# A change to a kernel

A Trainium2 kernel in Tile. Each change is traced through the code before it is run; then its result is given, and at the end why.

## The inputs

From the reference program:

~~~python
D_MODEL = 1024
BATCH = 1
SEQ = 256
DEPTH = 2
GRID_W = 64
CTX_LEN = 256
HEAD_DIM = 64
NA_HEADS = 8
NA_WIDTH = NA_HEADS * HEAD_DIM
NA_WIN_ROWS = 8
NA_WIN_COLS = 16
NA_QBLOCK_COLS = 16
NA_KBLOCK_COLS = 2 * NA_WIN_COLS
LRU_WIDTH = D_MODEL // 2
LRU_BLOCKS = 8
LRU_BLOCK = LRU_WIDTH // LRU_BLOCKS
LRU_CONV_W = 4
LRU_C = 8.0
MIX_WIDTH = NA_WIDTH + LRU_WIDTH
MIX_IN_WIDTH = 3 * NA_WIDTH + 2 * LRU_WIDTH
FNET_GROUPS = 4
N_EXPERTS = 16
N_EXPERT_GROUPS = 4
EXPERTS_PER_GROUP = N_EXPERTS // N_EXPERT_GROUPS
TOP_K = 2
D_FF_EXPERT = 512
N_EVEN_LAYERS = (DEPTH + 1) // 2
N_ODD_LAYERS = DEPTH // 2
RMS_EPS = 1e-6
MASK_VALUE = -1e30
kernel_name = "hybrid_na_rglru_fnet_grouped_moe"
~~~

The reference program's inputs, by name, type and shape:

~~~text
x: float32 [1, 256, 1024]
c: float32 [1, 1024]
ctx: float32 [1, 256, 1024]
c_ctx: float32 [1024]
ada_w: float32 [2, 1024, 6144]
ada_b: float32 [2, 6144]
norm_mix: float32 [2, 1024]
norm_ffn: float32 [2, 1024]
mix_w_in: float32 [1, 1024, 2560]
mix_w_out: float32 [1, 1024, 1024]
na_q_norm: float32 [1, 64]
na_k_norm: float32 [1, 64]
na_rpb: float32 [1, 8, 15, 31]
lru_conv_w: float32 [1, 4, 512]
lru_conv_b: float32 [1, 512]
lru_gate_r_w: float32 [1, 2, 8, 64, 64]
lru_gate_r_b: float32 [1, 2, 512]
lru_gate_i_w: float32 [1, 2, 8, 64, 64]
lru_gate_i_b: float32 [1, 2, 512]
lru_lambda: float32 [1, 2, 512]
fnet_w_out: float32 [1, 1024, 1024]
router_w: float32 [1024, 16]
router_bias: float32 [16]
moe_w_gate: float32 [2, 16, 1024, 512]
moe_w_up: float32 [2, 16, 1024, 512]
moe_w_down: float32 [2, 16, 512, 1024]
~~~

## The kernel

This version passes the check below. Parts that the changes do not touch are left out, as marked.

~~~python
from collections import deque
from contextlib import ExitStack, nullcontext
import concourse.bass as bass
import concourse.tile as tile
from concourse import mybir
from concourse._compat import with_exitstack
F32 = mybir.dt.float32
F32R = mybir.dt.float32r
BF16 = mybir.dt.bfloat16
I32 = mybir.dt.int32
AF = mybir.ActivationFunctionType
ALU = mybir.AluOpType
AX = mybir.AxisListType
D = 1024
T = 256
NH = 8
NE = 16
CAP = 64
EPS = 1e-6
NEG = 1e30
NSLOT = 16
PRI = 50
LOW = 60
ADA = [(0, 4), (0, 5), (0, 6), (0, 7), (0, 8), (0, 9), (1, 0), (1, 2), (1, 1), (1, 3), (1, 6)]
ON_PE = (2, 3, 9)
# ... lines 26 to 28 left out
ORDER = 'aaQBaaGaaaVpoaaaa'
EK = 'vgvgvggv'
EQ = 'vggvggvv'
EG = 'gggggvgv'
EV = 'vgvvggvv'
EO = 'vvvgvggvvgvvgvvg'
EF = 'vvggggvggvvggvgg'
W_K = ('31130222', '00133332', '03020224')
W_Q = ('01113011', '11312604')
W_G = ('32333144', '30245330')
W_V = ('32302246', '10113150')
W_A = ('0004010431', '0120140124')
W_P = '12462755'
HALVES = (0, 512, 1024)
CUTS = (0, 256, 512, 768, 1024)
class Chunk:
    def __init__(self, stream, name, src, by_cols=False):
        self.stream = stream
        self.name = name
        self.by_cols = by_cols
        self.src = [src[i] for i in range(2)]
        self.n = src.shape[2]
    def part(self, i):
        return self.stream.where[self.name, i][1]
    def ready(self, i):
        return (self.name, i) in self.stream.where
    def __getitem__(self, index):
        _, k, *cols = index
        if self.by_cols:
            c, = cols
            i, n = c.start // 512, c.start // 512 * 512
            return self.part(i)[:, k, c.start - n:c.stop - n]
        i, k = divmod(k, self.n)
        return self.part(i)[(slice(None), k, *cols)]
    def done(self, i):
        self.stream.give(self.keep(i))
    def used(self, k):
        if (k + 1) % self.n == 0:
            self.done(k // self.n)
    def keep(self, i):
        return self.stream.where.pop((self.name, i))[0]
class Stream:
    def __init__(self, nc, pool, n):
        self.nc = nc
        self.pool = pool
        self.free = deque(range(n))
        self.items = deque()
        self.where = {}
        self.chunks = {}
    def chunk(self, name, *spec):
        self.chunks[name] = Chunk(self, name, *spec)
        return self.chunks[name]
    def add(self, items):
        for it in items:
            self.items.extend([(it, 0), (it, 1)] if isinstance(it, Chunk) else [it])
    def tile(self, s, name, dt=F32):
        return self.pool.tile([128, 2048], dt, tag=f"slot{s}", name=name)
    def alloc(self, chunk, i):
        s = self.free.popleft()
        self.where[chunk.name, i] = s, self.tile(s, f"slot{s}").rearrange("p (k f) -> p k f", k=chunk.n)
    def pump(self):
        while self.items:
            c, i, *cols = self.items[0]
            if not isinstance(c, Chunk):
                self.nc.sync.dma_start(out=c, in_=i)
            elif c.ready(i) or self.free:
                if not c.ready(i):
                    self.alloc(c, i)
                sl = (slice(None), slice(None), *cols)
                self.nc.sync.dma_start(out=c.part(i)[sl], in_=c.src[i][sl])
            else:
                break
            self.items.popleft()
    def get(self, name):
        return self.chunks[name]
    def take(self):
        return self.free.popleft()
    def give(self, s):
        self.free.append(s)
        self.pump()
# ... lines 109 to 130 left out
):
    nc = tc.nc
    ve, ac, te, gp = nc.vector, nc.scalar, nc.tensor, nc.gpsimd
    ENG = {"v": ve, "g": gp}
    const = ctx.enter_context(tc.tile_pool(name="const", bufs=1))
    slots = ctx.enter_context(tc.tile_pool(name="slots", bufs=1))
    data = ctx.enter_context(tc.tile_pool(name="data", bufs=1))
    tiny = ctx.enter_context(tc.tile_pool(name="tiny", bufs=1))
    ps = ctx.enter_context(tc.tile_pool(name="ps", bufs=4, space=bass.MemoryType.PSUM))
    def acc(name="acc"):
        return ps.tile([128, 512], F32, tag="acc", name=name)
    def wps(name="w"):
        return ps.tile([128, 512], F32, tag="w", name=name, bufs=3)
    def gps(name="g"):
        return ps.tile([128, 512], F32, tag="g", name=name, bufs=1)
    def buf(name, tag, size, bufs):
        return data.tile([128, size], F32, tag=tag, name=name, bufs=bufs)
    def t8k(name):
        return buf(name, "t8k", 2048, 2)
    def t4k(name):
        return buf(name, "t4k", 1024, 4)
    def t2k(name):
        return buf(name, "t2k", 520, 4)
    def t1k(name):
        return buf(name, "t1k", 256, 2)
    def a8(name, shape):
        return data.tile(shape, F32, tag="a8", name=name)
    def b8(name, shape):
        return data.tile(shape, F32, tag="b8", name=name)
    def tn(shape, name, dt=F32, bufs=1):
        return tiny.tile(shape, dt, tag=name, name=name, bufs=bufs)
    st = Stream(nc, slots, NSLOT)
    def ada_item(l, j):
        return st.chunk(("a", l, j), ada_w[l, j])
    def win_item(i):
        return st.chunk(("win", i), w_in[i])
    def exp_items(l):
# ... lines 168 to 171 left out
        for n, p in order:
            pair = [st.chunk((n, l, e), {"g": moe_g, "u": moe_u, "d": moe_d}[n][l, e], n == "d")
                    for e in (2 * p, 2 * p + 1)]
            if (l, n, p) == (1, "d", 7):
                r += [(c, a // 512, slice(a % 512, a % 512 + b - a)) for a, b in zip(CUTS, CUTS[1:]) for c in pair]
            else:
                r += [(c, i) for i in range(2) for c in pair]
        return r
    WQ, WK, WV, WXB, WGB = range(5)
    s_h = [st.take() for _ in range(4)]
    smA = data.tile([94, 128], F32, tag="t1k", name="smA", bufs=2)
    smB = data.tile([96, 128], F32, tag="t1k", name="smB", bufs=2)
    cst = const.tile([128, 352], F32, name="cst")
    rw = const.tile([128, 8, 32], F32, name="rw")
    rb = const.tile([128, NE], F32, name="rb")
# ... lines 187 to 194 left out
    xt = data.tile([128, 2, D], F32, tag="x", name="xt")
# ... lines 196 to 202 left out
    def load_ada(ks):
        c = slice(ks[0] % 4 * 128, ks[-1] % 4 * 128 + 128)
        for j in (ks[0] // 4, 2 + ks[0] // 4):
            for i in range(2):
                nc.sync.dma_start(out=a_s[j].part(i)[:, :, c], in_=a_s[j].src[i][:, :, c])
    def load_wx(k):
        i, k = divmod(k, 4)
        nc.sync.dma_start(out=Wx.part(i)[:, k:k + 2], in_=Wx.src[i][:, k:k + 2])
# ... lines 211 to 222 left out
    cols = const.tile([128, 190], F32, name="cols")
# ... lines 224 to 237 left out
    sc32 = const.tile([128, 8, 32], F32, name="sc32")
    gp.memset(sc32, 0.0)
    ac.activation(sc32[:, :, 0:2], cols[:, 0:16].rearrange("p (k s) -> p k s", s=2), AF.Silu)
    qn8 = const.tile([128, 1], F32, name="qn8")
    ve.tensor_scalar(qn8, qn, 0.125, None, op0=ALU.mult)
    eps = const.tile([128, 1], F32, name="eps")
    ve.memset(eps, EPS)
    junk = const.tile([128, 1], F32, name="junk")
    cnt = const.tile([128, 2, 128], BF16, name="cnt")
    before = t1k("before")[:, 0:128]
# ... lines 248 to 250 left out
    modc = [const.tile([128, 48], F32, name=f"modc{l}") for l in range(2)]
    modx = const.tile([128, 16], F32, name="modx")
    a_col = {}
    def table(f, dep):
        return ac.activation(junk, dep, f, scale=0.0, bias=eps)
    def ada_te(l, parts, with_ctx=False, ps_=gps, after=None, used=None):
# ... lines 257 to 264 left out
        r = t1k("gvr")
        with tc.issue_after(after.ins) if after else nullcontext():
            ac.activation(r[0:m, 0:128], p[0:m, 0:128], AF.Copy)
        te.transpose(p[:, 128:128 + m], r[0:m, 0:128], ident[0:m, 0:m])
        def finish():
            q = 0
            while q < len(parts):
                o, n = parts[q][2], 1
                while q + n < len(parts) and parts[q + n][2] == o + n:
                    n += 1
                for first, dst in ((128, modc[l]), (129, modx))[:2 if with_ctx else 1]:
                    e = first + 32 * (q + n - 1) + 1
                    ve.tensor_tensor(dst[:, o:o + n], p[:, first + 32 * q:e:32], ada_b[l][:, o:o + n], op=ALU.add)
                q += n
        return finish
    def ada_pe(l, j, ps_=gps, after=None):
        W = st.get(("a", l, j))
        return ada_te(l, [(W, q * 128, 4 * j + q) for q in range(4)], ps_=ps_, after=after, used=W.used)
    def ada_step(l, j):
        while not st.get(("a", l, j)).ready(1):
            yield
        finish = ada_pe(l, j)
        yield
        finish()
        yield
    def ada_ve(l, j):
        W = st.get(("a", l, j))
        while not W.ready(0):
            yield
        r = buf("gva", "gva", 512, 1)
        with tc.high_priority(-LOW):
            ve.tensor_scalar(r, W[:, 0], sc32[:, 0, 0:1], None, op0=ALU.mult)
        yield
        for k in range(1, 8):
            while k == 4 and not W.ready(1):
                yield
            with tc.high_priority(-LOW):
                ve.scalar_tensor_tensor(r, W[:, k], sc32[:, k, 0:1], r, op0=ALU.mult, op1=ALU.add)
            W.used(k)
# ... lines 304 to 311 left out
    def split(dst_h, src, dst_l, eng):
        ac.activation(dst_h, src, AF.Copy)
        eng.tensor_tensor(dst_l, src, dst_h.bitcast(F32), op=ALU.subtract)
    def split_w(W, eng=gp):
        t = t4k("wp").bitcast(F32R)
        h, lo = t[:, 0:512], t[:, 512:1024]
        with tc.high_priority(PRI):
            split(h, W, lo, eng)
        return h, lo
    def mm3(p, lhs, rhs, start, stop):
        te.matmul(out=p, lhsT=lhs[0], rhs=rhs[0], start=start, stop=False)
        te.matmul(out=p, lhsT=lhs[0], rhs=rhs[1], start=False, stop=False)
        te.matmul(out=p, lhsT=lhs[1], rhs=rhs[0], start=False, stop=stop)
    def scale_col(name, mod, o, gain, s=slice(0, 8)):
        if name not in a_col:
            a_col[name] = const.tile([128, 8], F32, name=name)
        ve.scalar_tensor_tensor(a_col[name][:, s], mod[:, o + s.start:o + s.stop], 1.0, gain[:, s],
                                op0=ALU.add, op1=ALU.mult)
        return a_col[name]
    def gate_rows(l, o):
        dg = t4k("dg")
        dv = dg.rearrange("p (k c) -> p k c", k=8)
        gp.tensor_tensor(dv, ident[:, None, :].to_broadcast([128, 8, 128]),
                         modc[l][:, o:o + 8, None].to_broadcast([128, 8, 128]), op=ALU.mult)
        g = data.tile([128, D], F32, tag="gate", name="gate")
        for h in range(2):
            p = wps("gb")
            te.matmul(out=p, lhsT=ones, rhs=dg[:, h * 512:(h + 1) * 512], start=True, stop=True)
            ac.activation(g[:, h * 512:(h + 1) * 512], p, AF.Copy)
        return g
    def rms_scale(src, dst, tb):
        ss = tn([128, 1], "ss", bufs=2)
        jk = t2k("jk")[:, 0:512].bitcast(BF16)
        ac.activation(jk, src[:, tb], AF.Square, accum_out=ss)
        rs = tn([128, 1], "rs", bufs=2)
        ac.activation(rs, ss, AF.Sqrt, scale=1.0 / D, bias=eps)
        ve.reciprocal(rs, rs)
        return ve.tensor_scalar(dst[:, tb], src[:, tb], rs, None, op0=ALU.mult)
    class Task:
        def __init__(self, *gens):
            self.gens = deque(gens)
        def __call__(self, n=1):
            while n > 0 and self.gens:
                if next(self.gens[0], self) is self:
                    self.gens.popleft()
                else:
                    n -= 1
            return not self.gens
    neg = tn([128, 8], "sp0")
    ve.tensor_scalar(neg, lam, -1.0, 0.0, op0=ALU.mult, op1=ALU.max)
    z = tn([128, 8], "sp1")
    def softplus_exp():
        ac.activation(z, lam, AF.Abs)
        ac.activation(z, z, AF.Exp, scale=-1.0)
    table(AF.Sqrt, sc32[:, 0, 0:1])
    spm8 = const.tile([128, 8], F32, name="spm8")
    sp4 = const.tile([128, 8], F32, name="sp4c")
# ... lines 369 to 385 left out
    h4 = [st.tile(s, "h", F32R).rearrange("p (k t) -> p k t", k=4) for s in s_h]
# ... lines 387 to 393 left out
    def transposed(k):
        p = wps("tp")
        for i in range(4):
            src = xn if i < 2 else xc
            te.transpose(p[:, i * 128:(i + 1) * 128], src[:, i % 2, k * 128:(k + 1) * 128], ident)
        return p
# ... lines 400 to 412 left out
    def rows(p, w, nt, k):
        for t in range(nt):
            c = slice(t * 128, (t + 1) * 128)
            mm3(p[t], (hH[k][:, c], hL[k][:, c]), w, k == 0, k == 7)
    def channels(p, w, n, k):
        for b in range(4):
            c = slice(b * 128, (b + 1) * 128)
            first, last = (True, True) if n == 512 else (b % 2 == 0, b % 2 == 1)
            mm3(p[b], (w[0][:, c], w[1][:, c]), (hH[k][:, 0:n], hL[k][:, 0:n]), k == 0 and first, k == 7 and last)
    xp = [acc("xb") for _ in range(4)]
    def ada_first(ks):
        ada_te(0, [(a_s[j], k % 4 * 128, 4 * j + k % 4) for j in (ks[0] // 4, 2 + ks[0] // 4) for k in ks], True)()
# ... lines 425 to 440 left out
    bg = [st.tile(s, "bg") for s in s_bg]
# ... lines 442 to 449 left out
    for c in ORDER:
        st.add(named[c] if c in named else [ada_item(*next(ada))])
    st.add([(rw, router_w), (rb, router_b[None, :].to_broadcast([128, NE]))])
    st.add([ada_item(*a) for n in FILL0 for a in n])
# ... lines 454 to 460 left out
    kT, qg = (st.tile(s, "kq") for s in s_kq)
# ... lines 462 to 474 left out
    def convolution():
        for cb in range(4):
            xv = xvs[cb]
            o = xcT[:, cb].rearrange("p (s t) -> p s t", s=2)
            ve.tensor_scalar(o, xv[:, :, 0:256], conv_w[:, cb:cb + 1], conv_b[:, cb:cb + 1], op0=ALU.mult, op1=ALU.add)
            for tap in range(1, 4):
                c = tap * 4 + cb
                ve.scalar_tensor_tensor(o, xv[:, :, tap:tap + 256], conv_w[:, c:c + 1], o, op0=ALU.mult, op1=ALU.add)
            yield
    def gemm(W, step, on):
        w = {k: split_w(W[:, k], ENG[on[k]]) for k in range(2)}
        for k in range(8):
            if k + 2 < 8:
                w[k + 2] = split_w(W[:, k + 2], ENG[on[k + 2]])
                W.used(k + 2)
            step(w.pop(k), k)
            yield
    def evacuate(ps_, dsts):
        with tc.high_priority(PRI):
            for t, (p, dst) in enumerate(zip(ps_, dsts)):
                if t % 2:
                    ve.tensor_copy(dst, p)
                else:
                    ac.activation(dst, p, AF.Copy)
    def head_norm(ps_, dstT, gain):
# ... lines 500 to 519 left out
    yl = data.tile([128, D], F32, tag="gate", name="yl")
    yv = yl.rearrange("p (b t) -> p b t", b=4)
    class Recurrence:
        def __init__(self, d):
            self.d = d
# ... lines 525 to 537 left out
        def scan(self):
            d, R, I = self.d, self.R, self.I
            A = b8("A", [128, 4, 512])
# ... lines 541 to 558 left out
            for cb in range(4):
                h = A[:, cb]
                if d == 0:
                    ve.tensor_tensor_scan(h[:, 256:512], R[:, cb, 256:512], I[:, cb, 256:512], 0.0,
                                          op0=ALU.mult, op1=ALU.add)
                    ve.tensor_tensor_scan(yv[:, cb], R[:, cb, 0:256], I[:, cb, 0:256], h[:, 511:512],
                                          op0=ALU.mult, op1=ALU.add)
                else:
                    ve.tensor_tensor_scan(h[:, ::-1], R[:, cb, ::-1], I[:, cb, ::-1], 0.0, op0=ALU.mult, op1=ALU.add)
                    ve.tensor_tensor(yv[:, cb], yv[:, cb], h[:, 0:256], op=ALU.add)
# ... lines 569 to 573 left out
    scan = [Task(r.scan()) for r in rec]
    side = Task(*[(ada_step if i in ON_PE else ada_ve)(*a) for i, a in enumerate(ADA)])
    for n, _ in enumerate(gemm(st.get(("win", WK)), lambda w, k: rows(kp, w, 4, k), EK)):
        conv(int(W_K[2][n]))
# ... lines 578 to 616 left out
    def cat_rec():
        for b in range(4):
            gp.tensor_tensor(yv[:, b], gT[:, b], yv[:, b], op=ALU.mult)
            split(catH[:, 4 + b], yv[:, b], catL[:, 4 + b], gp)
            yield
    units = [(h, tb) for h in range(NH) for tb in range(2)]
    s_of, P_of, PT_of = {}, {}, {}
    def scores(u):
        h, tb = units[u]
        r = slice(64 * (h % 2), 64 * (h % 2) + 64)
        s_of[u] = s = wps("s")
        te.matmul(out=s, lhsT=qT[r, h // 2, tb * 128:(tb + 1) * 128], rhs=kT[r, h // 2, :], start=True, stop=True)
    def softmax(u):
        h, tb = units[u]
        s = s_of.pop(u)
        sl = s[:, 0:256].rearrange("p (m c) -> p m c", m=4)
        ve.tensor_tensor(sl, sl, bias_t[h // 4][:, h % 4, 2 - 2 * tb:6 - 2 * tb, :], op=ALU.add)
        mx = tn([128, 1], "mx", bufs=4)
        ve.tensor_reduce(mx, s, axis=AX.X, op=ALU.max, negate=True)
        P = t2k("P")[:, 0:512]
        sm = tn([128, 1], "sm", bufs=4)
        ac.activation(P, s, AF.Exp, bias=mx, accum_out=sm)
        P_of[u] = P, sm
    def probs(u):
        P, sm = P_of[u]
        ve.reciprocal(sm, sm)
        ve.tensor_scalar(P, P, sm, None, op0=ALU.mult)
    def probs_t(u):
        h, tb = units[u]
        if tb == 0:
            PT_of[h] = t4k("PT").rearrange("p (c t) -> p c t", c=4)
        P, _ = P_of.pop(u)
        w = wps("pt")
        for c in range(4):
            te.transpose(w[:, c * 128:(c + 1) * 128], P[:, c * 128:(c + 1) * 128], ident)
        ac.activation(PT_of[h][:, :, tb * 128:(tb + 1) * 128], w.rearrange("p (c t) -> p c t", c=4), AF.Copy)
    def weighted(h):
        av = gps("av")
        for c in range(4):
            for i in range(2):
                te.matmul(out=av[64 * i:64 * i + 64, 0:256], lhsT=v[:, c, (h + i) * 64:(h + i + 1) * 64],
                          rhs=PT_of[h + i][:, c], start=(c == 0), stop=(c == 3))
        split(catH[:, h // 2], av[:, 0:256], catL[:, h // 2], ve)
    def attention():
        n = len(units)
        for u in range(n + 4):
# ... lines 663 to 673 left out
            if 0 <= u - 3 < n:
                probs_t(u - 3)
            if u >= 4 and (u - 4) % 4 == 3:
                weighted(units[u - 4][0] - 1)
            yield
    def add_gated(p, gate, tb, c, eng=ve):
        n = c.stop - c.start
        m = t2k("gm")
        ve.tensor_tensor(m[:, 0:n], p, gate[:, c], op=ALU.mult)
        eng.tensor_tensor(xt[:, tb, c], xt[:, tb, c], m[:, 0:n], op=ALU.add)
    def project(srcH, srcL, W, order, on):
        p = [acc("mix") for _ in range(4)]
        steps = [(k, h) for k in order for h in range(2)]
        def piece(i):
            k, h = steps[i]
            r = split_w(W(k // 4)[:, k % 4, h * 512:(h + 1) * 512], ENG[on[i]])
            if h:
                W(k // 4).used(k % 4)
            return r
# ... lines 693 to 709 left out
    for n in range(10):
        if n < 2:
            cat(2)
        else:
            mp = next(mix)
        att(int(W_A[1][n]))
        side(int(W_A[0][n]))
    att(99)
    gate = gate_rows(0, 16)
    for n, _ in enumerate(mix):
        side(int(W_P[n]))
    side(99)
    def normed(p4, gate, into=None):
        xn = t8k("xn").rearrange("p (t c) -> p t c", t=2) if into is None else into
        table(AF.Sqrt, p4[0][:, 0:1])
        for tb in range(2):
            for h in range(2):
                add_gated(p4[tb * 2 + h], gate, tb, slice(h * 512, (h + 1) * 512))
            last = rms_scale(xt, xn, tb)
        return xn, last
    def moe(l, xn, store):
        a2 = scale_col(f"a2_{l}", modc[l], 32, g_ffn[l])
        b2 = modc[l][:, 24:32]
        pre = table(AF.Sigmoid, xn[:, 1, 0:1])
        fins = fill(l, 0, pre)
        h2T = t8k("h2T").rearrange("p (k t) -> p k t", k=8)
        for kk in range(4):
            p = wps("tp")
            for i in range(4):
                k = 2 * kk + i // 2
                at = te.transpose(p[:, i * 128:(i + 1) * 128], xn[:, i % 2, k * 128:(k + 1) * 128], ident)
            for i in range(2):
                k = 2 * kk + i
                pv = p[:, i * 256:(i + 1) * 256]
                if i:
                    ve.tensor_scalar(h2T[:, k], pv, a2[:, k:k + 1], b2[:, k:k + 1], op0=ALU.mult, op1=ALU.add)
                else:
                    ac.activation(h2T[:, k], pv, AF.Identity, scale=a2[:, k:k + 1], bias=b2[:, k:k + 1])
        for f in fins:
            f()
        lg = wps("lg")
        last = ac.activation(junk, h2T[:, 6, 0:1], AF.Sigmoid, scale=0.0, bias=eps)
        for k in range(8):
            q = slice(32 * (k % 4), 32 * (k % 4) + 32)
            at = te.matmul(out=lg[q, 0:T], lhsT=rw[:, k, :], rhs=h2T[:, k, :], start=(k < 4), stop=(k >= 4))
        lr = t1k("lr")
        ve.tensor_copy(lr, lg[:, 0:T])
        lv = lg[:, T:T + 32].rearrange("p (t e) -> p t e", t=2)
        for tb in range(2):
            at = te.matmul(out=lv[:, tb], lhsT=lr[:, tb * 128:(tb + 1) * 128], rhs=pick, start=True, stop=True)
        sc = tn([128, 2, NE], "sc")
        ac.activation(sc, lv, AF.Sigmoid)
        pre = table(AF.Silu, sc[:, 0, 0:1])
        with tc.issue_after(at.ins):
            fins = fill(l, 1, pre)
        xh = b8("xh", [128, 2, D]).bitcast(F32R)
        xl = a8("xl", [128, 2, D]).bitcast(F32R)
        with tc.issue_after(last.ins):
            for tb in range(2):
                ac.activation(xh[:, tb], xn[:, tb], AF.Copy)
        for tb in range(2):
            gp.tensor_tensor(xl[:, tb], xn[:, tb], xh[:, tb].bitcast(F32), op=ALU.subtract)
        sel = tn([128, 2, NE], "sel")
        ve.tensor_tensor(sel, sc, rb[:, None, :].to_broadcast([128, 2, NE]), op=ALU.add)
        def place(val, n, name):
            d = buf("cmp", "gva", 512, 1)[:, 0:128].rearrange("p (n a b) -> p n a b", a=4, b=4)[:, 0:n]
            ve.tensor_tensor(d, val[:, :, None, :].to_broadcast([128, n, 4, 4]),
                             val[:, :, :, None].to_broadcast([128, n, 4, 4]), op=ALU.subtract)
            ve.tensor_tensor(d, d, ties[:, None].to_broadcast([128, n, 4, 4]), op=ALU.is_gt)
            r = tn([128, n, 4], name)
            ve.reduce_sum(r.rearrange("p n c -> p (n c)"), d.rearrange("p n c i -> p (n c) i"), axis=AX.X)
            return r
        sv = sel.rearrange("p t (g e) -> p (t g) e", e=4)
        pe = place(sv, 8, "pe")
        top = tn([128, 8, 4], "top")
        ve.scalar_tensor_tensor(top, pe, 2.0, sv, op0=ALU.is_lt, op1=ALU.mult)
        gs = tn([128, 2, 4], "gs")
        ve.reduce_sum(gs.rearrange("p t g -> p (t g)"), top, axis=AX.X)
        pg = place(gs, 2, "pg")
        ing = tn([128, 8], "ing")
        ve.tensor_scalar(ing, pg.rearrange("p t g -> p (t g)"), 0.0, None, op0=ALU.is_equal)
        oh = tn([128, 2, NE], "oh", BF16)
        ve.scalar_tensor_tensor(oh.rearrange("p t (g e) -> p (t g) e", e=4), pe, 2.0,
                                ing[:, :, None].to_broadcast([128, 8, 4]), op0=ALU.is_lt, op1=ALU.mult)
        rk = wps("rk")
        te.matmul(out=rk[:, 0:32], lhsT=cnt[:, 0], rhs=oh.rearrange("p t e -> p (t e)"), start=True, stop=False)
        te.matmul(out=rk[:, 16:32], lhsT=cnt[:, 1], rhs=oh[:, 0], start=False, stop=True)
        te.matmul(out=rk[:, 32:48], lhsT=cnt[:, 1], rhs=oh[:, 0], start=True, stop=False)
        te.matmul(out=rk[:, 32:48], lhsT=cnt[:, 1], rhs=oh[:, 1], start=False, stop=True)
        gates = tn([128, 2, NE], "gates")
        ve.tensor_tensor(gates, sc, oh, op=ALU.mult)
        sg = tn([128, 2], "sg")
        ve.reduce_sum(sg, gates, axis=AX.X)
        ve.reciprocal(sg, sg)
        ve.tensor_tensor(gates, gates, sg[:, :, None].to_broadcast([128, 2, NE]), op=ALU.mult)
        rank = tn([128, 2, NE], "rank")
        ve.scalar_tensor_tensor(rank, rk[:, 0:32].rearrange("p (t e) -> p t e", t=2), 1.0, oh, op0=ALU.add, op1=ALU.mult)
        cm = tn([128, 1], "cm")
        ve.reduce_max(cm, rk[:, 32:48], axis=AX.X)
        ci = tn([128, 1], "ci", I32)
        ve.tensor_copy(ci, cm)
        over = tn([128, 2, NE], "over")
        at = ve.scalar_tensor_tensor(over, rank, float(CAP), gates, op0=ALU.is_gt, op1=ALU.mult)
        with tc.issue_after(at.ins):
            for f in fins:
                f()
        sg_of = {}
        def gather(b):
            e = 4 * b
            S = t2k("S")[:, 0:512].bitcast(F32R)
            s4 = S.rearrange("p (t e c) -> p t e c", t=2, e=4)
            ve.tensor_tensor(s4, iota1[:, None, None, :].to_broadcast([128, 2, 4, 64]),
                             rank[:, :, e:e + 4, None].to_broadcast([128, 2, 4, 64]), op=ALU.is_equal)
            xg = t8k("xg").rearrange("p (k c) -> p k c", k=8)
            for kk in range(4):
                if kk == 2:
                    yield xg
                p = wps("xg")
                for i in range(2):
                    k = 2 * kk + i
                    n = 0
                    for xx in (xh, xl):
                        for tb in range(2):
                            at_xg[0] = te.matmul(out=p[:, i * 256:(i + 1) * 256], lhsT=xx[:, tb, k * 128:(k + 1) * 128],
                                                 rhs=S[:, tb * 256:(tb + 1) * 256], start=(n == 0), stop=(n == 3))
                            n += 1
                for i in range(2):
                    k = 2 * kk + i
                    pv = p[:, i * 256:(i + 1) * 256]
                    if i:
                        ve.tensor_scalar(xg[:, k], pv, a2[:, k:k + 1], b2[:, k:k + 1], op0=ALU.mult, op1=ALU.add)
                    else:
                        ac.activation(xg[:, k], pv, AF.Identity, scale=a2[:, k:k + 1], bias=b2[:, k:k + 1])
            SG = buf("SG", "gva", 512, 1)
            gp.tensor_tensor(SG.rearrange("p (t e c) -> p t e c", t=2, e=4), s4.bitcast(F32),
                             gates[:, :, e:e + 4, None].to_broadcast([128, 2, 4, 64]), op=ALU.mult)
            sg_of[b] = SG
            yield xg
        def half(i):
            return slice(64 * i, 64 * i + 64)
        yacc = [acc("ya") for _ in range(4)]
        at_xg = [None]
        xg = [*gather(0)][-1]
        with tc.issue_after(at_xg[0].ins):
            fins = fill(l, 2)
        pend = None
        def scatter(p, yH, yL, ST, tbs=(0, 1)):
            for tb in tbs:
                for h in range(2):
                    for n, y in enumerate((yH, yL)):
                        te.matmul(out=yacc[tb * 2 + h], lhsT=ST[:, tb * 128:(tb + 1) * 128], rhs=y[:, h * 512:(h + 1) * 512],
                                  start=(p == 0 and n == 0), stop=(n == 1 and p == (6 if store else 7)))
        def finish(c, yH, yL, ST):
            n = c.stop - c.start
            w = wps("z")
            z = [w[:, tb * n:tb * n + n] for tb in range(2)]
            for tb in range(2):
                for i, y in enumerate((yH, yL)):
                    te.matmul(out=z[tb], lhsT=ST[:, tb * 128:(tb + 1) * 128], rhs=y[:, c], start=(i == 0), stop=(i == 1))
            for tb in range(2):
                add_gated(z[tb], gate, tb, c)
                nc.sync.dma_start(out=out[tb * 128:(tb + 1) * 128, c], in_=xt[:, tb, c])
        def up(p, xg):
            i0 = 2 * (p % 2)
            gu = [wps("g"), wps("u")]
            for n, q in zip("gu", gu):
                W = [st.get((n, l, 2 * p + i)) for i in range(2)]
                for k in range(8):
                    for i in range(2):
                        te.matmul(out=q[half(i), :], lhsT=xg[:, k, half(i0 + i)], rhs=W[i][:, k],
                                  start=(k == 0), stop=(k == 7))
                    for i in range(2):
                        W[i].used(k)
            act = t2k("act")[:, 0:512]
            ac.activation(act, gu[0], AF.Silu)
            ve.tensor_tensor(act, act, gu[1], op=ALU.mult)
            w = gps("st")
            for tb in range(2):
                te.transpose(w[:, tb * 128:(tb + 1) * 128], sg_of[p // 2][:, tb * 256 + i0 * 64:tb * 256 + i0 * 64 + 128], ident)
            gcol = tn([128, 1], "gcol", bufs=2)
            ve.reduce_sum(gcol, w[:, 0:256], axis=AX.X)
            ST = t1k("ST").bitcast(F32R)
            ve.tensor_scalar(ST, w[:, 0:256], 0.0, None, op0=ALU.is_gt)
            return p, act, gcol, ST
        def transposed_act(act):
            w = gps("at")
            for q in range(4):
                te.transpose(w[:, q * 128:(q + 1) * 128], act[:, q * 128:(q + 1) * 128], ident)
            aT = t2k("aT")[:, 0:512]
            ve.tensor_copy(aT, w)
            return aT
        def down(p, aT, gcol, ST):
            last = store and p == 7
            if last:
                for i in range(4):
                    add_gated(yacc[i], gate, i // 2, slice(i % 2 * 512, i % 2 * 512 + 512), gp)
            yH = t4k("yH").bitcast(F32R)
            yL = t4k("yL").bitcast(F32R)
            W = [st.get(("d", l, 2 * p + i)) for i in range(2)]
            cuts = CUTS if last else HALVES
            for c in map(slice, cuts, cuts[1:]):
                dn = wps("dn")[:, 0:c.stop - c.start]
                for fc in range(4):
                    for i in range(2):
                        te.matmul(out=dn[half(i), :], lhsT=aT[:, fc * 128 + 64 * i:fc * 128 + 64 * i + 64],
                                  rhs=W[i][:, fc, c], start=(fc == 0), stop=(fc == 3))
                ac.activation(yH[:, c], dn, AF.Copy, scale=gcol)
                ve.scalar_tensor_tensor(yL[:, c], dn, gcol, yH[:, c].bitcast(F32), op0=ALU.mult, op1=ALU.subtract)
                if last:
                    finish(c, yH, yL, ST)
                if c.stop % 512 == 0:
                    for i in range(2):
                        W[i].done(c.start // 512)
            return p, yH, yL, ST
        early = None
        for p in range(8):
            if p == 2:
                scatter(*pend)
                pend = None
                gate = gate_rows(l, 40)
                overflow(l, ci, over, xh, xl, a2, b2, gate)
            u = early or up(p, xg)
            if p == 0:
                for f in fins:
                    f()
            if pend:
                scatter(*pend, (0,))
            if p < 6 and p % 2 == 0:
                nxt = gather(p // 2 + 1)
            if p < 6 and not pend:
                xg_ = next(nxt)
            if store and p == 6:
                early = up(7, xg)
            act_t = transposed_act(u[1])
            if pend:
                scatter(*pend, (1,))
                if p < 6:
                    xg_ = next(nxt)
            if p == 5 and l == 0:
                load_dft()
            pend = down(u[0], act_t, *u[2:])
            if p % 2 == 1 and p < 7:
                xg = xg_
        if not store:
            scatter(*pend)
        return yacc, gate
    def overflow(l, ci, over, xh, xl, a2, b2, gate):
        n = nc.values_load(ci[0:1, 0:1], min_val=0, max_val=T)
        with tc.If(n > CAP):
            h2T = t8k("oh").rearrange("p (k t) -> p k t", k=8)
            for tb in range(2):
                for q in range(2):
                    xs = t2k("ox")[:, 0:512]
                    c = slice(q * 512, (q + 1) * 512)
                    ve.tensor_tensor(xs, xh[:, tb, c].bitcast(F32), xl[:, tb, c].bitcast(F32), op=ALU.add)
                    p = wps("ot")
                    for i in range(4):
                        te.transpose(p[:, i * 128:(i + 1) * 128], xs[:, i * 128:(i + 1) * 128], ident)
                    for i in range(4):
                        k = q * 4 + i
                        ve.tensor_scalar(h2T[:, k, tb * 128:(tb + 1) * 128], p[:, i * 128:(i + 1) * 128],
                                         a2[:, k:k + 1], b2[:, k:k + 1], op0=ALU.mult, op1=ALU.add)
            for e in range(NE):
                for f in range(4):
                    fs = slice(f * 128, (f + 1) * 128)
                    p = wps("og")
                    for j, src in enumerate((moe_g, moe_u)):
                        W = t4k("ow").rearrange("p (k f) -> p k f", k=8)
                        for i in range(2):
                            nc.gpsimd.dma_start(out=W[:, 4 * i:4 * i + 4], in_=src[l, e, i, :, :, fs])
                        for k in range(8):
                            te.matmul(out=p[:, j * 256:(j + 1) * 256], lhsT=W[:, k], rhs=h2T[:, k], start=(k == 0), stop=(k == 7))
                    a = t1k("oa")
                    ac.activation(a, p[:, 0:256], AF.Silu)
                    ve.tensor_tensor(a, a, p[:, 256:512], op=ALU.mult)
                    for h in range(2):
                        c = slice(h * 512, (h + 1) * 512)
                        Wd = t2k("owd")[:, 0:512]
                        nc.gpsimd.dma_start(out=Wd, in_=moe_d[l, e, h, :, f])
                        for tb in range(2):
                            y = wps("oy")
                            te.matmul(out=y, lhsT=a[:, tb * 128:(tb + 1) * 128], rhs=Wd, start=True, stop=True)
                            m = t2k("om")[:, 0:512]
                            ve.scalar_tensor_tensor(m, y, over[:, tb, e:e + 1], gate[:, c], op0=ALU.mult, op1=ALU.mult)
                            ve.tensor_tensor(xt[:, tb, c], xt[:, tb, c], m, op=ALU.add)
    def fill(l, n, after=None):
        return [ada_pe(*a, ps_=(gps, wps)[i], after=after) for i, a in enumerate((FILL0, FILL1)[l][n])]
    def load_dft():
        dts.append(t2k("dft")[:, 0:514].rearrange("p (t c) -> p t c", t=2))
        st.items.appendleft((dts[0], dft))
        st.pump()
    dts = []
    xn, _ = normed(mp, gate)
    yacc, gate = moe(0, xn, False)
    xn, last = normed(yacc, gate, a8("xn", [128, 2, D]))
    dt = dts[0]
    a1 = scale_col("a1_1", modc[1], 8, g_mix[1])
    b16 = const.tile([128, 8], F32, name="b16")
    ve.tensor_scalar(b16, modc[1][:, 0:8], 16.0, None, op0=ALU.mult)
    side = Task(*[ada_ve(*a) for a in A1_LATE if a[1] < 10])
    Y = t8k("Y").rearrange("p (k c) -> p k c", k=8)
    for cb in range(8):
        with tc.issue_after(last.ins):
            side()
        p = wps("f1")
        for tb in range(2):
            te.matmul(out=p[:, 0:257], lhsT=xn[:, tb, cb * 128:(cb + 1) * 128], rhs=dt[:, tb], start=(tb == 0), stop=(tb == 1))
        y = Y[:, cb]
        ve.tensor_scalar(y[:, 0:129], p[:, 0:129], a1[:, cb:cb + 1], None, op0=ALU.mult)
        ve.tensor_tensor(y[:, 0:1], y[:, 0:1], b16[:, cb:cb + 1], op=ALU.add)
        ac.activation(y[:, 129:256], p[:, 130:257], AF.Copy, scale=a1[:, cb:cb + 1])
    fH = b8("fH", [128, 8, T]).bitcast(F32R)
    fL = a8("fL", [128, 8, T]).bitcast(F32R)
    for gp2 in range(2):
        Yg = Y[:, 4 * gp2:4 * gp2 + 4].rearrange("p (g b) c -> p g b c", g=2)
        pc, pn, pq = acc("pc"), acc("pn"), acc("pq")
        c3 = pc[:, 0:258].rearrange("p (g t) -> p g t", g=2)
        n3 = pn[:, 0:258].rearrange("p (g t) -> p g t", g=2)
        q3 = pq[:, 0:254].rearrange("p (g t) -> p g t", g=2)
        for b in range(2):
            k = dict(start=(b == 0), stop=(b == 1))
            te.matmul(out=q3, lhsT=dt[:, b, 129:257], rhs=Yg[:, :, b, 129:256], **k)
            te.matmul(out=c3, lhsT=dt[:, b, 0:128], rhs=Yg[:, :, b, 0:129], **k)
            te.matmul(out=n3[0:32], lhsT=dt[:, b, 128:160], rhs=Yg[:, :, b, 0:129], **k)
        qs = t2k("qs")[:, 0:254].rearrange("p (g t) -> p g t", g=2)
        ac.activation(qs, q3, AF.Copy)
        fm = [t2k("fm")[:, 0:512].rearrange("p (g t) -> p g t", g=2) for _ in range(2)]
        for i, (first, second) in enumerate(((ALU.subtract, ALU.add), (ALU.add, ALU.subtract))):
            f = fm[i]
            ac.activation(f[:, :, 0:129:128], c3[:, :, 0:129:128], AF.Copy)
            ve.tensor_tensor(f[:, :, 1:128], c3[:, :, 1:128], qs, op=first)
            ve.tensor_tensor(f[:, :, 255:128:-1], c3[:, :, 1:128], qs, op=second)
            if i:
                ac.activation(f[0:1, :, 0:129], n3[0:1], AF.Copy)
                ac.activation(f[0:1, :, 255:128:-1], n3[0:1, :, 1:128], AF.Copy)
            fh, fl = (z.rearrange("p (g m) t -> p g m t", m=2)[:, 2 * gp2:2 * gp2 + 2, i] for z in (fH, fL))
            split(fh, f, fl, ve)
        side(3)
    gate = gate_rows(1, 16)
    for mp in project(fH, fL, lambda h: st.get(("fw", h)), range(8), EF):
        side(2)
    side(99)
    xn, _ = normed(mp, gate)
    moe(1, xn, True)
def lay_out(x, c, ctx, c_ctx, ada_w, ada_b, norm_mix, norm_ffn, mix_w_in, mix_w_out, na_q_norm, na_k_norm, na_rpb,
            lru_conv_w, lru_conv_b, lru_gate_r_w, lru_gate_r_b, lru_gate_i_w, lru_gate_i_b, lru_lambda,
            fnet_w_out, router_w, router_bias, moe_w_gate, moe_w_up, moe_w_down):
    import numpy as np
    f = np.float32
    r = {}
    r["x_in"] = np.asarray(x)[0]
    r["ctx_in"] = np.asarray(ctx)[0]
    r["ada_w"] = np.asarray(ada_w).reshape(2, 2, 4, 128, 12, 512).transpose(0, 4, 1, 3, 2, 5)
    r["w_in"] = np.asarray(mix_w_in)[0].reshape(2, 4, 128, 5, 512).transpose(3, 0, 2, 1, 4)
    r["w_out"] = np.asarray(mix_w_out)[0].reshape(2, 2, 2, 128, D).transpose(0, 1, 3, 2, 4)
    order = np.concatenate([np.arange(129), np.arange(255, 128, -1)])
    r["fnet_w"] = np.asarray(fnet_w_out)[0].reshape(4, 256, D)[:, order]
    r["fnet_w"] = r["fnet_w"].reshape(2, 2, 2, 128, D).transpose(0, 1, 3, 2, 4)
    r["moe_g"] = np.asarray(moe_w_gate).reshape(2, NE, 2, 4, 128, 512).transpose(0, 1, 2, 4, 3, 5)
    r["moe_u"] = np.asarray(moe_w_up).reshape(2, NE, 2, 4, 128, 512).transpose(0, 1, 2, 4, 3, 5)
    r["moe_d"] = np.asarray(moe_w_down).reshape(2, NE, 4, 128, 2, 512).transpose(0, 1, 4, 3, 2, 5)
    cc = np.stack([np.asarray(c)[0].reshape(8, 128), np.asarray(c_ctx).reshape(8, 128)], axis=1).reshape(16, 128)
    rows = [cc, np.asarray(norm_mix).reshape(16, 128), np.asarray(norm_ffn).reshape(16, 128),
            np.asarray(lru_conv_b)[0].reshape(4, 128), np.asarray(lru_conv_w)[0].reshape(16, 128),
            np.asarray(lru_gate_r_b)[0].reshape(8, 128), np.asarray(lru_gate_i_b)[0].reshape(8, 128),
            np.asarray(lru_lambda)[0].reshape(8, 128),
            np.tile(np.asarray(na_q_norm)[0], 2)[None], np.tile(np.asarray(na_k_norm)[0], 2)[None],
            np.asarray(ada_b).reshape(96, 128)]
    r["small"] = np.concatenate(rows, axis=0)
    gw = np.stack([np.asarray(lru_gate_r_w)[0], np.asarray(lru_gate_i_w)[0]])
    gw = gw.reshape(2, 2, 4, 2, 64, 64).transpose(3, 4, 0, 1, 2, 5).reshape(128, 2, 2, 4, 64)
    r["gate_w"] = gw
    r["router_w"] = np.pad(np.asarray(router_w).reshape(8, 128, 16).transpose(1, 0, 2), ((0, 0), (0, 0), (0, 16)))
    r["router_b"] = np.asarray(router_bias)
    rpb = np.asarray(na_rpb)[0]
    qc = np.arange(64)
    kc = np.arange(64)
    dc = np.clip(kc[None] - qc[:, None], -15, 15) + 15
    cs = np.clip(qc - 8, 0, 48)[:, None]
    valid = (kc[None] >= cs) & (kc[None] < cs + 16)
    nb = np.full((2, 64, NH, 6, 64), -NEG, f)
    for par in range(2):
        for m in range(6):
            t = rpb[:, m - 2 - par + 7][:, dc].transpose(1, 0, 2)
            nb[par, :, :, m] = np.where(valid[:, None, :], t, f(-NEG))
    r["na_bias"] = nb.reshape(128, NH, 6, 64)
    p = np.arange(128)
    i4 = np.arange(4)
    cst = np.zeros((128, 352), f)
    cst[:, 0:128] = np.eye(128)
    cst[:, 128:256] = 1.0
    cst[:, 256:320] = np.arange(1, 65)
    cst[:, 320:336] = np.where(i4[None] < i4[:, None], f(-1.2e-38), f(0)).reshape(16)
    cst[:, 336:352] = p[:, None] % 32 == np.arange(16)[None]
    r["tri"] = (p[:, None] < p[None]).astype(f)
    r["consts"] = cst
    n = np.arange(256)
    ang = 2.0 * np.pi * ((n[:, None] * n[None]) % 256) / 256.0
    m = np.concatenate([np.cos(ang)[:, :129], np.sin(ang)[:, :128]], axis=1) / 16.0
    r["dft"] = m.astype(f).reshape(2, 128, 257).transpose(1, 0, 2)
    return {k: np.ascontiguousarray(a) for k, a in r.items()}
def kernel(**inputs):
    import numpy as _np
    import concourse.bacc as _bacc
    import concourse.tile as _tile
    from concourse import mybir as _mybir
    from concourse.bass_utils import run_bass_kernel_spmd as _run
    nc = _bacc.Bacc("TRN2", target_bir_lowering=False, num_devices=1)
    arrays = {f"in_{n}_dram": a for n, a in lay_out(**inputs).items()}
    args = {n[3:-5]: nc.dram_tensor(n, a.shape, _mybir.dt.from_np(a.dtype), kind="ExternalInput").ap() for n, a in arrays.items()}
    o = nc.dram_tensor("out_0_dram", (T, D), F32, kind="ExternalOutput").ap()
    with _tile.TileContext(nc) as tc:
        hybrid_layers(tc, out=o, **args)
    r = _run(nc, [arrays], core_ids=[0])
    return _np.asarray(r.results[0]["out_0_dram"]).reshape(1, T, D)
~~~

## The check

Each version is built for the chip and then run in the instruction-level simulator with its race detector on. The run must end, and the outputs must be finite and agree with the reference within bounds. A version can fail by a data race, a semaphore race, a deadlock, NaN or inf, wrong values, a read of memory that it has not written, or a refusal by the build. The simulator fills memory that was never written with NaN and refuses most reads of bytes that still belong to an earlier tile. Tile gives a tile its slot at its first write; tiles of one tag take their slots in the order in which the code first writes them, while other ready work may be reordered; a deadlock over slots is found when the kernel is built. The race detector takes semaphore waits and drains, with what follows from them, as order. Queue order serves between TensorE's matmuls and transposes, except in the row-tile case below; on another engine it does not order a compute instruction's write after an earlier compute instruction's read, whatever the distance. It also counts as data races, when nothing orders them, two engines on one PSUM bank and 32-partition quadrant, reads included; two matmuls from different row tiles of one tiling mode into one bank and quadrant; and two Pool instructions in which different Q7 cores both read or both write the same 16 partitions, the cores being counted from each operand's start partition. A wait on an engine's compute instruction covers its earlier compute instructions. Most reads of SBUF or PSUM bytes last written under another tensor's name are refused, padding included.

## Change 1, to the kernel above

~~~diff
--- before.py
+++ after.py
@@ -922,36 +922,37 @@
                         W[i].done(c.start // 512)
             return p, yH, yL, ST
         early = None
-        for p in range(8):
-            if p == 2:
+        with tc.manual_schedule(engines={mybir.EngineType.PE}):
+            for p in range(8):
+                if p == 2:
+                    scatter(*pend)
+                    pend = None
+                    gate = gate_rows(l, 40)
+                    overflow(l, ci, over, xh, xl, a2, b2, gate)
+                u = early or up(p, xg)
+                if p == 0:
+                    for f in fins:
+                        f()
+                if pend:
+                    scatter(*pend, (0,))
+                if p < 6 and p % 2 == 0:
+                    nxt = gather(p // 2 + 1)
+                if p < 6 and not pend:
+                    xg_ = next(nxt)
+                if store and p == 6:
+                    early = up(7, xg)
+                act_t = transposed_act(u[1])
+                if pend:
+                    scatter(*pend, (1,))
+                    if p < 6:
+                        xg_ = next(nxt)
+                if p == 5 and l == 0:
+                    load_dft()
+                pend = down(u[0], act_t, *u[2:])
+                if p % 2 == 1 and p < 7:
+                    xg = xg_
+            if not store:
                 scatter(*pend)
-                pend = None
-                gate = gate_rows(l, 40)
-                overflow(l, ci, over, xh, xl, a2, b2, gate)
-            u = early or up(p, xg)
-            if p == 0:
-                for f in fins:
-                    f()
-            if pend:
-                scatter(*pend, (0,))
-            if p < 6 and p % 2 == 0:
-                nxt = gather(p // 2 + 1)
-            if p < 6 and not pend:
-                xg_ = next(nxt)
-            if store and p == 6:
-                early = up(7, xg)
-            act_t = transposed_act(u[1])
-            if pend:
-                scatter(*pend, (1,))
-                if p < 6:
-                    xg_ = next(nxt)
-            if p == 5 and l == 0:
-                load_dft()
-            pend = down(u[0], act_t, *u[2:])
-            if p % 2 == 1 and p < 7:
-                xg = xg_
-        if not store:
-            scatter(*pend)
         return yacc, gate
     def overflow(l, ci, over, xh, xl, a2, b2, gate):
         n = nc.values_load(ci[0:1, 0:1], min_val=0, max_val=T)
~~~

### Trace

1. The diff has one hunk.
 - It adds `with tc.manual_schedule(engines={mybir.EngineType.PE}):` around the expert loop of `moe`, including the closing `if not store: scatter(*pend)`.
 - The body is otherwise only indented. No buffer, shape, index, tag or instruction changes.
 - The TensorE instructions traced inside come under it: `scatter`, `gate_rows`, `overflow`, `up`, the rest of `gather`, `transposed_act`, `down`, `finish`.
 - They touch the PSUM tags `acc` (4), `w` (3) and `g` (1), and, among others, the SBUF tags `t1k` (2), `t2k` (4), `t4k` (4), `t8k` (2), `gva`, and the weight slots.

2. What does the new line alter? Its argument names PE alone. By its name, TensorE instructions inside keep the order in which the code writes them, and the scheduler may no longer move a ready matmul ahead of a blocked one. Other engines remain free. Data dependencies always point back in the code, so they cannot form a cycle. A slot wait can point forward: the first write of a new tile waits for every access to the old tile, including accesses written later. The test is therefore to find a tile whose first write precedes, in code, the last access of the tile it replaces.

3. First trip, p=0. Before the loop, `fins = fill(l, 2)` opens, where the list has entries, one `gps` tile and then a `wps` tile (`ps_=(gps, wps)[i]`). `up(0)` next takes two `w` tiles and `gps("st")`, with bufs=1. The old `g` tile is last read by `finish`, called after `up(0)`. Does PE stall for ever at the `st` transposes? The reads in `finish` are `ve.tensor_tensor(dst[:, o:o + n], p[:, first + 32 * q:e:32], ...)` on VectorE, which is not in the set. Their producer transposes were traced before the loop, so VectorE may run them early and release `g`. The `w` count is one plus two, which fits three. No later PE instruction is needed, so this closes.

4. Trips p=0 and p=1 for `t8k`, `gva` and `ST`. At p=0 `gather(1)` takes a second `xg` and stops at its first yield. At p=1 `up(1)` is written, then `scatter(*pend, (0,))`, then `transposed_act`, then `scatter(*pend, (1,))`, and only then the remaining gather, which writes `SG(1)` into the single `gva` buffer. The last read of `SG(0)` is the pair of transposes in `up(1)`, earlier in code. `ST(0)` and `ST(1)` fill the two `t1k` slots. Nothing points forward here.

5. p=2. `scatter(*pend)` comes first and ends the use of `ST(1)`, `yH(1)` and `yL(1)`. `gate_rows` then takes one `t4k` and two `w` tiles, each read immediately. `overflow` puts its body inside `tc.If`. Its tiles are consumed in code order, so PE order adds no slot cycle. How an `If` combines with the new context is not visible in the print, so nothing rests on it.

6. Middle trips, p=3 to 5. The code order is `up(p)`, `scatter(p-1,(0,))`, `transposed_act(p)`, `scatter(p-1,(1,))`, `down(p)`. `up(4)` writes `ST(4)` into the slot of `ST(2)`, whose last reader is `scatter(2,(1,))` at p=3, already past. `up(5)` likewise reuses the slot of `ST(3)`, finished at p=4. For `t4k`, `down(5)` reuses the buffers of `yH(3)` and `yL(3)`, last read at p=4. All reuse looks backward.

7. p=6 in layer 0, where `store` is False. The order is the same as step 6: `up(6)` reuses the slot of `ST(4)`, read for the last time at p=5. No cycle appears. At p=7 `early` is None and `up(7)` is written after `scatter(5,(1,))`, so that is sound too.

8. p=6 in layer 1, where `moe(1, xn, True)` sets `store`. Now `if store and p == 6: early = up(7, xg)` stands between the halves of `scatter(5)`. The written order is:
 - `up(6)`, giving `ST(6)`;
 - `scatter(*pend, (0,))` with pend = (5, yH, yL, ST(5));
 - `up(7)`;
 - `transposed_act(u[1])` for pair 6;
 - `scatter(*pend, (1,))`, reading `ST[:, 128:256]` of `ST(5)`.

9. Does `up(7)` need a slot that is still held? `ST = t1k("ST").bitcast(F32R)` uses `buf(name, "t1k", 256, 2)`. The live `t1k` tiles are `ST(5)` and `ST(6)`. `ST(6)` is read in trip 7. `ST(5)` is read by `scatter(5,(1,))`, which is written after `up(7)`. So the VectorE write `ve.tensor_scalar(ST, w[:, 0:256], 0.0, None, op0=ALU.is_gt)` for `ST(7)` must wait for `scatter(5,(1,))` on PE. That alone is harmless, since PE can continue while VectorE waits.

10. Does PE reach `scatter(5,(1,))`? The same VectorE instruction reads `w = gps("st")` of pair 7, and tag `g` has `bufs=1`. The next PE work after `up(7)` is `transposed_act(6)`: `w = gps("at")`, then `te.transpose(w[:, q * 128:(q + 1) * 128], act[...], ident)`. Its first transpose needs the `st` tile released, hence needs the `ST(7)` write completed. The chain is:
 - PE `at(6)` transpose waits for `st(7)` to be released;
 - that waits for VectorE's `ST(7)` write;
 - that waits for the slot of `ST(5)`;
 - that waits for PE `scatter(5,(1,))`, which is queued behind the `at(6)` transpose.

 With PE held to code order the circle is closed.

11. Why does this not hold in the version before? Without the context, the matmuls of `scatter(5,(1,))` are ready: `yH(5)`, `yL(5)` and `ST(5)` were produced in earlier trips, `yacc` is a separate `acc` tile, and they are not first writes of a new tile. The scheduler may place them ahead of `at(6)`, which frees `ST(5)`. Only the new line forbids that.

12. Could another slot break the circle? A third `t1k` slot does not exist, and `ST(6)` cannot be released earlier, because its reader `scatter(6, ...)` is written after `down(6)`. The single `g` buffer has no alternative either. Reordering VectorE does not help, since the `ST(7)` write itself is the blocked instruction. The other `t1k` users (`smA`, `smB`, `before`, `lr`, `gvr`, `oa`) are traced before `up(5)` in layer 1 and leave no spare.

13. Remaining places, briefly. In p=7 of layer 1, `down(7)` with `last` takes `dn` and `z` from `w`, each read by ScalarE or VectorE in code order. Weight slots are reallocated by `W[i].used(k)` and `done`, after their matmuls in code. `mybir` is imported, so the enum name resolves. No operand, bank or memory access is new, so races and stale reads gain no source.

14. Weighing. The slot cycle of steps 9 and 10 is certain on every schedule that keeps PE in written order, and it would be found when slots are assigned at build. The doubt left is whether the context enforces strict written order or rejects the `If`. The forecast is a deadlock over the `t1k` and `g` slots at p=6 of the second layer.

Verdict before the run: it deadlocks (chance of passing: 9 in 100).

### Result

The version deadlocked.

~~~text
DeadlockException: Deadlock detected!
Tile at_11533 (needed by I-11534, InstMatmult from kernel.py::897) is waiting for a slot of tag 'g' of pool 'ps' (bufs=1); all of that tag's slots are held by st_11526.
Tile ST_11531 (needed by I-11532, InstTensorScalarPtr from kernel.py::892) is waiting for a slot of tag 't1k' of pool 'data' (bufs=2); all of that tag's slots are held by ST_11348, ST_11483.
If the tiles on a line above must be live at the same time, raise bufs= for their tag or give some of them another tag.
  line 1122, in kernel: with _tile.TileContext(nc) as tc:
~~~

## Trying a fix

Steps 8 to 10 found it: at_11533 is pair 6's transpose behind st_11526 of pair 7, and ST_11531 is pair 7's, kept out by ST_11348 (pair 5) and ST_11483 (pair 6). The repair must queue `scatter(5,(1,))` before `up(7)`.

~~~diff
--- before.py
+++ after.py
@@ -940,6 +940,4 @@
                 if p < 6 and not pend:
                     xg_ = next(nxt)
-                if store and p == 6:
-                    early = up(7, xg)
                 act_t = transposed_act(u[1])
                 if pend:
@@ -947,4 +945,6 @@
                     if p < 6:
                         xg_ = next(nxt)
+                if store and p == 6:
+                    early = up(7, xg)
                 if p == 5 and l == 0:
                     load_dft()
~~~

ST(5) now has its last reader before ST(7) is written, and at(6) takes the g slot before st(7). Two gcol tiles, three w tiles and four t2k tiles still suffice, and no weight slot is given back between the old and new places of `up(7)`. The remaining risk is a later stall in `down(7)` or `finish`, whose w tiles appear to be read in code order. It weighs little. Chance of passing: 88 in 100.

The patched version passed the check.

The run confirms that the two slot waits no longer close a circle with TensorE still pinned; the patched version was not run on a chip. The patch cures the fault for the check. It gives up writing `up(7, xg)` before pair 6's `transposed_act` and the second half of pair 5's scatter, but keeps it before `down` of pair 6. The try's "must" was too strong. By the code, writing pair 6's `transposed_act` before `up(7, xg)` would break the circle even with the second half of pair 5's scatter still after `up(7, xg)`; that was not run. A third `t1k` buffer is another place to mend, untested and dependent on SBUF space.

## Why change 1 failed

The rule is that a slot wait may point forward in the code only while the engine that performs the last access can still reach it. Under `tc.manual_schedule(engines={mybir.EngineType.PE})` TensorE cannot pass a blocked transpose, an order that follows from the context's name and that the result bears out. Before the change, the scheduler was free to put the ready scatter matmuls ahead of that transpose.

On a chip. The build stops while the instructions are being ordered, so no program exists and nothing reaches a chip.

The trace in hindsight. Steps 9 and 10 decided the case and hold: `t1k` with two buffers, `g` with one, and `scatter(5,(1,))` written behind the `at(6)` transpose. The pair numbers come from the code, since the message gives only tile ids.

The results bear on the doubt in steps 5 and 14. The deadlock fits a context that holds TensorE to written order, and the patched version's pass shows that the `tc.If` inside it is accepted. Step 2 took that meaning from the name alone. Step 3 rested on the left-out `FILL` lists and part of `ada_te`; the patched version's pass shows no stall there.

To carry over. When a change pins one engine to written order, look for a tile whose first write precedes, in code, the pinned engine's last access of the tile it replaces. Then check whether the work between those two points itself waits for that first write, here through a one-buffer PSUM tag.
